# A change to a kernel

A Trainium2 kernel in Tile. Each change is traced through the code before it is run; then its result is given, and at the end why.

## The inputs

From the reference program:

~~~python
D_MODEL = 2048
BATCH = 1
SEQ = 1024
DEPTH = 1
HEAD_DIM = 128
N_Q_HEADS = 8
N_KV_HEADS = 2
GQA_GROUP = N_Q_HEADS // N_KV_HEADS
ATTN_WIDTH = N_Q_HEADS * HEAD_DIM
KV_WIDTH = N_KV_HEADS * HEAD_DIM
WINDOW = 128
BLOCK = 128
SPAN = BLOCK + 2 * WINDOW
N_BUCKETS = 32
MAX_DISTANCE = 128
POOL_SIZES = (2, 4, 8, 16)
N_POOL_GROUPS = len(POOL_SIZES)
POOL_WIDTH = D_MODEL // 2
POOL_GROUP_WIDTH = POOL_WIDTH // N_POOL_GROUPS
SPLIT_WIDTHS = (ATTN_WIDTH, KV_WIDTH, KV_WIDTH, ATTN_WIDTH, POOL_WIDTH, POOL_WIDTH)
SPLIT_POINTS = tuple(int(s) for s in np.cumsum(SPLIT_WIDTHS)[:-1])
IN_WIDTH = int(sum(SPLIT_WIDTHS))
N_BRANCHES = 2
EPS = 1e-6
NEG_INF = -1e30
kernel_name = "hybrid_swa_pool_gated_encoder"
_drawn_inputs = setup_inputs
def setup_inputs(seed: int = 0) -> dict:
    key = jax.random.key(seed)
    ks = jax.random.split(key, 18)
    D = D_MODEL
    nrm = lambda k, shape, s: jax.random.normal(k, shape, jnp.float32) * s
    return {
        "x": nrm(ks[0], (BATCH, SEQ, D), 1.0),
        "c": nrm(ks[1], (BATCH, D), 1.0),
        "rel_bias_table": nrm(ks[2], (N_BUCKETS, N_Q_HEADS), 0.5),
        "w_ada": nrm(ks[3], (DEPTH, D, 3 * D), 0.1 * D ** -0.5),
        "b_ada": nrm(ks[4], (DEPTH, 3 * D), 0.02),
        "pre_norm_g": 1.0 + nrm(ks[5], (DEPTH, D), 0.05),
        "post_norm_g": 1.0 + nrm(ks[6], (DEPTH, D), 0.05),
        "w_in": nrm(ks[7], (DEPTH, D, IN_WIDTH), D ** -0.5),
        "attn_sink": nrm(ks[8], (DEPTH, N_Q_HEADS), 0.5),
        "w_pool_group": nrm(ks[9], (DEPTH, N_POOL_GROUPS, POOL_GROUP_WIDTH, POOL_GROUP_WIDTH),
                            POOL_GROUP_WIDTH ** -0.5),
        "pool_scale": 1.0 + nrm(ks[10], (DEPTH, POOL_WIDTH), 0.1),
        "w_branch_attn": nrm(ks[11], (DEPTH, ATTN_WIDTH, D), ATTN_WIDTH ** -0.5),
        "w_branch_pool": nrm(ks[12], (DEPTH, POOL_WIDTH, D), POOL_WIDTH ** -0.5),
        "w_merge": nrm(ks[13], (DEPTH, D, N_BRANCHES * D), D ** -0.5),
        "b_merge": nrm(ks[14], (DEPTH, N_BRANCHES * D), 0.02),
        "w_out": nrm(ks[15], (DEPTH, D, D), D ** -0.5),
    }
def setup_inputs(seed=0):
    import zlib
    import numpy as np
    out = dict(_drawn_inputs(seed))
    spreads = {}
    factors = {'rel_bias_table': 8.0,
     'b_ada': 2.788,
     'pre_norm_g': 8.0,
     'post_norm_g': 8.0,
     'attn_sink': 8.0,
     'pool_scale': 8.0,
     'w_branch_attn': 5.722,
     'b_merge': 37.48}
    for name, (base, spread) in spreads.items():
        noise = np.random.default_rng([zlib.crc32(name.encode()), seed]).standard_normal(out[name].shape)
        drawn = base * np.exp(spread * noise) if base else spread * noise
        out[name] = __import__('jax').numpy.asarray(drawn.astype(out[name].dtype))
    for name, factor in factors.items():
        out[name] = (out[name] * factor).astype(out[name].dtype)
    return out
~~~

## The kernel

This version passes the check below. Parts that the changes do not touch are left out, as marked.

~~~python
import math
from collections import deque
from contextlib import ExitStack
import numpy as np
import concourse.bass as bass
import concourse.tile as tile
from concourse import mybir
from concourse.masks import make_identity
from concourse._compat import with_exitstack
F32 = mybir.dt.float32
F32R = mybir.dt.float32r
AF = mybir.ActivationFunctionType
# ... lines 13 to 16 left out
P = 128
S = 1024
D = 2048
KT = D // P
# ... lines 21 to 29 left out
COL_Q, COL_K, COL_V, COL_GA, COL_U, COL_GP = 0, 1024, 1280, 1536, 2560, 3584
HALF = KT // 2
SEEDED = ("z0", "z1")
MOVING = ("B11", "T3", "T2", "B21", "T4", "T1", "B22")
@with_exitstack
def encoder_layer(ctx: ExitStack, tc: tile.TileContext, x, c, table, w_ada, b_ada, pre_g,
# ... lines 36 to 42 left out
    def pool(name, bufs=1, **kw):
        return tc.tile_pool(name=name, bufs=bufs, reuse_waits="tile", **kw)
    const = ctx.enter_context(pool("const"))
    big = ctx.enter_context(pool("big", 56))
    wp = ctx.enter_context(pool("wpool"))
    dram = ctx.enter_context(tc.tile_pool(name="dram", bufs=1, space=DRAM))
    psum = ctx.enter_context(tc.tile_pool(name="psum", bufs=4, space=PSUM))
    cnt, pairs_, last_mm, last_lo, last_hi = [0], [0], [None], [None], [None]
    def uid(s):
        cnt[0] += 1
        return f"{s}_{cnt[0]}"
    def bank(tag, name="b"):
        return psum.tile([P, 512], F32, tag=tag, name=uid(name), bufs=1 if tag in SEEDED else 2)
    def slot(name, dt=F32R, shape=(P, 512)):
        return big.tile(list(shape), dt, tag="big", name=uid(name))
    def f32(ap):
        return ap.bitcast(F32)
    def split(hi, lo, src):
        last_hi[0] = nc.scalar.activation(hi, src, AF.Copy)
        return nc.vector.tensor_tensor(lo, src, f32(hi), ALU.subtract)
# ... lines 63 to 67 left out
    def add(o, a, b, eng=None):
        (eng or nc.vector).tensor_tensor(o, a, b, ALU.add)
    def sub(o, a, b, eng=None):
        (eng or nc.vector).tensor_tensor(o, a, b, ALU.subtract)
# ... lines 72 to 82 left out
    sc = const.tile([P, KT], F32, name="sc")
    modc = const.tile([P, 2, KT], F32, name="modc")
    rstd = const.tile([P, NB], F32, name="rstd")
    NIN = 4608
    KS = 4
    RAMP = 6
# ... lines 89 to 100 left out
    mt_d = {n: dram.tile([KS * P, 512], F32, name=f"mt_{n}") for n in ("T1", "T2", "T3", "T4")}
    def put(op, name, j, src):
        hi, lo = op[name][j] or (slot(f"{name}h"), slot(f"{name}l"))
        split(hi, lo, src)
        op[name][j] = (hi, lo)
    def new_op(n=4):
        return {m: [None] * n for m in MOVING}
    def pre_op(j, h1, h2, tmp):
        sub(h1[j][1], h1[j][1], h1[j][0])
        t2 = tmp()
        sub(t2, h2[j][1], h1[j][1])
        return t2
    def ktile(kh, j):
        return 2 * j + kh
    def load_raws(w, n0, row0, js):
        nj = len(js)
        r0 = row0 + ktile(0, js[0]) * P
        rows = w[r0:r0 + 2 * nj * P, n0:n0 + 256].rearrange("(j k p) n -> k p j n", k=2, p=P)
        if nj == 2:
            r = wp.tile([P, 2, 2, 256], F32, tag="raw", name=uid("raw"), bufs=4)
            halves = [r[:, 0], r[:, 1]]
        else:
            halves = [wp.tile([P, 4, 256], F32, tag="raw", name=uid("raw"), bufs=4) for _ in range(2)]
        for kh in range(2):
            load(halves[kh], rows[kh])
        return [[h[:, :, nt * P:(nt + 1) * P] for h in halves] for nt in range(2)]
    def load_parts(ev, part):
        parts = {}
        for blk in ("22", "21", "11", "12"):
            parts[blk] = ev.tile([P, 512], F32, tag="ev", name=uid("part"))
            load(parts[blk], part(blk))
        return parts
    def strassen(w, n0, row0, js, op, finish, part=None, raws=None, swap=False):
        nj = len(js)
        raws = raws or fetched.popleft()
        (a11, a12), (a21, a22) = raws
        parts = load_parts(evs[0], part) if callable(part) else part
        def prep(src):
            hi = wp.tile([P, nj, P], F32R, tag="whi", name=uid("whi"), bufs=4)
            lo = wp.tile([P, nj, P], F32R, tag="wlo", name=uid("wlo"), bufs=4)
            last_lo[0] = split(hi, lo, src)
            return hi, lo
        def product(wts, mov, ps, fresh=False):
            hi, lo = wts
            for n, (w_, m_) in enumerate(((hi, 0), (hi, 1), (lo, 0))):
                for i, j in enumerate(js):
                    last_mm[0] = nc.tensor.matmul(ps, w_[:, i], op[mov][j][m_],
                                                  start=fresh and i == 0 and n == 0,
                                                  stop=i == nj - 1 and n == 2, skip_group_check=True)
        def new(name):
            return evs[0].tile([P, 512], F32, tag="ev", name=uid(name))
        def read(name, blk, ps):
            t = new(name)
            if part is None or name == "u2":
                nc.scalar.activation(t, ps, AF.Copy)
                ps = t
            if part is not None:
                add(t, ps, parts[blk])
            return t
        def result(blk, ps):
            if part is None:
                finish(blk, ps, None, new("c"))
            else:
                finish(blk, ps, parts[blk], parts[blk])
        pairs_[0] += 1
        bx, bz, bv = bank("mm", "X"), bank(SEEDED[pairs_[0] % 2], "Z"), bank("mm", "V")
        product(prep(a11), "B11", bx, True)
        nc.scalar.activation(bz, bx, AF.Copy)
        yield
        s3 = wp.tile([P, nj, P], F32, tag="ws", name=uid("ws"))
        sub(s3, a11, a21)
        product(prep(s3), "T3", bv, True)
        p7 = read("p7", "22", bv)
        yield
        add(a21, a21, a22)
        sub(a11, a21, a11)
        product(prep(a11), "T2", bz)
        u2 = read("u2", "21", bz)
        yield
        product(prep(a12), "B21", bx)
        result("11", bx)
        sub(a12, a12, a11)
        yield
        def t4():
            product(prep(a22), "T4", bv)
            finish("21", bv, u2, u2)
        def t1():
            product(prep(a21), "T1", bz)
            u4 = new("u4")
            nc.scalar.activation(u4, bz, AF.Copy)
            add(p7, p7, u4)
            finish("22", None, None, p7)
        for f in (t1, t4) if swap else (t4, t1):
            f()
            yield
        product(prep(a12), "B22", bz)
        result("12", bz)
        yield
    def block(d, n0):
        def at(blk):
            r0 = n0 + (P if blk[0] == "2" else 0)
            s0 = 512 if blk[1] == "2" else 0
            return d[r0:r0 + P, s0:s0 + 512]
        return at
    def to_dram(dst):
        def finish(blk, ps, addend, res):
            if ps is not None and addend is None:
                nc.scalar.activation(res, ps, AF.Copy)
            elif ps is not None:
                add(res, ps, addend)
            store(dst(blk), res)
        return finish
    late, evs, fetched, wanted_w = [], [None], deque(), deque()
    def fetch_weights():
        if wanted_w:
            fetched.append(load_raws(*wanted_w.popleft(), range(4)))
    def flush():
        if late:
            next(late.pop())
    def run(gen, side=None, every=(0, 2, 4, 6), at=None, then=None, ahead=True):
        for i in range(7):
            if i == 2:
                flush()
            else:
                next(gen)
            for f in (then or {}).get(i, ()):
                f()
            if i == 3 and ahead:
                fetch_weights()
            if at and i == at[0]:
                at[1]()
            if side and i in every:
                placed(side.popleft())
        late.append(gen)
    def weight_of(n0):
        return (w_in, n0) if n0 < NIN else (w_merge, n0 - NIN)
# ... lines 237 to 241 left out
    evs[0] = ev = ev_ctx.enter_context(pool("ev1", 9, side="right"))
    early = ExitStack()
    ep = early.enter_context(pool("early", side="right"))
    rows = ev.tile([P, 512], F32, tag="ev", name="rows")[0:104, 0:P]
    for r0, src in ((0, c[0]), (16, b_ada[0, 0:D]), (32, b_ada[0, D:2 * D]),
                    (48, pre_g[0]), (64, b_merge[0]), (96, pool_scale[0])):
        n = src.shape[0] // P
        side_load(rows[r0:r0 + n, :], src.rearrange("(r p) -> r p", p=P))
# ... lines 250 to 252 left out
    pr = bank("at")
    nc.tensor.transpose(pr[:, 0:104], rows, ident[0:104, 0:104])
    nc.vector.tensor_copy(cols, pr[:, 0:104])
    nc.scalar.activation(sc, cols[:, 0:16], AF.Silu)
    scz = xa2.tile([P, KT, 32], F32, name="scz")
    nc.vector.memset(scz, 0.0)
    nc.vector.tensor_copy(scz[:, :, 0], sc)
    XT = [rp.tile([P, HALF, 512], F32, name=f"XT{s}") for s in range(2)]
    xts = {}
    def fetch_rows_of_x(s):
        for si in range(4 * s, 4 * s + 4):
            for q in range(4):
                xts[si, q] = slot("xt", F32)
                (nc.scalar.dma_start if si < 2 and q % 2 else load)(xts[si, q], x[si * P:(si + 1) * P, q * 512:(q + 1) * 512])
    junk = [bank("at", "junk") for _ in range(2)]
    def norm_rows(si):
        ssq = ep.tile([P, 8], F32, tag="ssq", name=f"ssq{si}", bufs=4)
        for q in range(4):
            xt = xts[si, q]
            if q % 2 == 0:
                nc.scalar.activation(junk[0], xt, AF.Square, accum_out=ssq[:, q:q + 1])
            else:
                nc.vector.scalar_tensor_tensor(junk[1], xt, 1.0, xt, op0=ALU.mult, op1=ALU.mult,
                                               accum_out=ssq[:, q:q + 1])
        nc.vector.tensor_reduce(ssq[:, 4:5], ssq[:, 0:4], op=ALU.add, axis=AX.X)
        nc.scalar.activation(ssq[:, 5:6], ssq[:, 4:5], AF.Sqrt, bias=eps_t, scale=1.0 / D)
        nc.vector.reciprocal(rstd[:, si:si + 1], ssq[:, 5:6])
        for q in range(2):
            xt = xts[si, q]
            if q == 0:
                nc.vector.tensor_scalar(xt, xt, rstd[:, si:si + 1], None, op0=ALU.mult)
            else:
                nc.scalar.activation(xt, xt, AF.Copy, scale=rstd[:, si:si + 1])
            pt = bank(("mm", SEEDED[si % 2])[q], "XT1")
            for j in range(4):
                nc.tensor.transpose(pt[:, j * P:(j + 1) * P], xt[:, j * P:(j + 1) * P], ident)
            dst = XT[si // 4][:, 4 * q:4 * q + 4, (si % 4) * P:(si % 4 + 1) * P]
            src = pt.rearrange("p (k t) -> p k t", k=4)
            if q == 0:
                nc.vector.tensor_copy(dst, src)
            else:
                nc.scalar.activation(dst, src, AF.Copy)
    def ada_cols(kc, m, g, n=512):
        return w_ada[kc * P:(kc + 1) * P, g * D + m * n:g * D + (m + 1) * n]
    last_pm = [None]
    def mod_columns(m, acc, n=512):
        nk = n // P
        pm = bank("at", "PM")
        for g in range(2):
            for k in range(nk):
                last_pm[0] = nc.tensor.matmul(pm[:, nk * g + k:nk * g + k + 1],
                                              acc[:, g, k * P:(k + 1) * P], ones, start=True, stop=True)
        ks = slice(nk * m, nk * m + nk)
        add(modc[:, :, ks], pm[:, 0:2 * nk].rearrange("p (g k) -> p g k", g=2),
            cols[:, 16:48].rearrange("p (g k) -> p g k", g=2)[:, :, ks])
        nc.vector.scalar_tensor_tensor(modc[:, 1, ks], modc[:, 1, ks], 1.0,
                                       cols[:, 48 + nk * m:48 + nk * m + nk], op0=ALU.add, op1=ALU.mult)
    def new_acc():
        return xa2.tile([P, 2, 512], F32, tag="acc", name=uid("acc"))
    def ada_slots(m, queue):
        tiles = []
        for kc in range(KT):
            tiles.append(slot("ada", F32, (P, 2, 256)))
            queue(tiles[kc], w_ada[kc * P:(kc + 1) * P, 0:2 * D].rearrange("p (g n) -> p g n", g=2)
                  [:, :, m * 256:(m + 1) * 256])
        return tiles
    def modulation(m, tiles):
        pv = []
        def step(b):
            if b == 0:
                pv.extend(bank("sc", "GEMV")[:, 0:256] for _ in range(2))
            with ExitStack() as order:
                order.enter_context(tc.manual_schedule(engines={mybir.EngineType.PE}))
                for g in range(2):
                    for kc in range(4 * b, 4 * b + 4):
                        r = kc % 4 * 32
                        nc.tensor.matmul(pv[g][r:r + 32, :], scz[:, kc, :], tiles[kc][:, g], start=b == 0,
                                         stop=b == 3, tile_position=(0, r))
            if b == 3:
                acc = new_acc()[:, :, 0:256]
                nc.scalar.activation(acc[:, 0], pv[0], AF.Copy)
                nc.vector.tensor_copy(acc[:, 1], pv[1])
                mod_columns(m, acc, 256)
        return [lambda b=b: step(b) for b in range(4)]
    def modulation_steps(m):
        st_ = {}
        def step(kc):
            if kc == 0:
                st_["acc"] = new_acc()
            if kc == KT:
                mod_columns(m, st_["acc"])
                return
            acc = st_["acc"]
            at = xa.tile([P, 2, 512], F32, tag="xa", name=uid("ada"))
            for g in range(2):
                side_load(at[:, g], ada_cols(kc, m, g))
            if kc == 0:
                nc.vector.tensor_scalar(acc, at, sc[:, 0:1], None, op0=ALU.mult)
            else:
                nc.vector.scalar_tensor_tensor(acc, at, sc[:, kc:kc + 1], acc, op0=ALU.mult, op1=ALU.add)
        return [lambda kc=kc: step(kc) for kc in range(KT + 1)]
    def modulate(eng, t, k):
        a, b = modc[:, 1, k:k + 1], modc[:, 0, k:k + 1]
        if eng is nc.scalar:
            eng.activation(t, t, AF.Identity, scale=a, bias=b)
        else:
            eng.tensor_scalar(t, t, a, b, op0=ALU.mult, op1=ALU.add)
    op = new_op()
    PAIRS = (NIN + 2 * D) // 256
    ORDER = ([COL_K, COL_V] + [b + i * 256 for i in range(4) for b in (COL_Q, COL_GA)]
             + [b + i * 256 for i in range(4) for b in (COL_U, COL_GP)]
             + [NIN + i * 256 for i in range(16)])
    def claim(js):
        for j in js:
            for name in MOVING:
# ... lines 368 to 392 stand in the diff
            s_()
    fetch_rows_of_x(0)
    fetch_rows_of_x(1)
    ada = [ada_slots(0, load)]
# ... lines 397 to 418 stand in the diff
        for n, f in enumerate(modulation(m, ada[m])):
            side[g0 + (m - 1) * n] = f
        for n, f in enumerate(fill_steps(m)):
            side[f0 + 2 * n] = f
    def ramp_pair(jj, i, parts, at):
        w, n0 = weight_of(ORDER[i])
        dst = block(part_d, ORDER[i]) if jj else block(ramp_d[i], 0)
# ... lines 426 to 433 stand in the diff
    parts = {}
    for i in range(RAMP):
        ramp_pair(0, i, None, (4, lambda: parts.update({0: load_parts(ev, block(ramp_d[0], 0))}))
                  if i == RAMP - 1 else None)
    assert not side
    ramp.close()
    pev = ramp.enter_context(pool("rampev", 6))
    for i in range(RAMP):
        ramp_pair(1, i, parts[i], (3, lambda i=i: parts.update({i + 1: load_parts(pev, block(ramp_d[i + 1], 0))}))
                  if i < RAMP - 1 else None)
    flush()
    ramp.close()
    xa = mid.enter_context(pool("xa", 5))
    i = RAMP
    def pass1(n, side, every=(0, 2, 4, 6), then=None):
        nonlocal i
        for m in range(n):
            w, n0 = weight_of(ORDER[i])
            run(strassen(w, n0, 0, range(4), op, to_dram(block(part_d, ORDER[i]))),
                side, every, None, then if m == n - 1 else None)
            i += 1
    gate_ctx = ExitStack()
    gp = gate_ctx.enter_context(pool("gatep"))
    gacc = gp.tile([P, D], F32, name="gacc")
    def gate_step(kc, q):
        qs = slice(q * 1024, (q + 1) * 1024)
        at = xa.tile([P, 1024], F32, tag="xa", name=uid("gada"))
        side_load(at, w_ada[kc * P:(kc + 1) * P, 2 * D + q * 1024:2 * D + (q + 1) * 1024])
        if kc == 0:
            nc.vector.tensor_scalar(gacc[:, qs], at, sc[:, 0:1], None, op0=ALU.mult)
        else:
            nc.vector.scalar_tensor_tensor(gacc[:, qs], at, sc[:, kc:kc + 1], gacc[:, qs],
                                           op0=ALU.mult, op1=ALU.add)
    tab = gp.tile([33, NH], F32, name="tab")
    lines = {}
    def fetch_lines():
        nc.gpsimd.memset(tab, 1.0)
        side_load(tab[0:32, :], table)
        lines["oh"] = ev.tile([P, 512], F32, tag="ev", name="oh")[0:33, :]
        side_load(lines["oh"], onehot)
    def bias_lines():
        oh = lines["oh"]
        pb = bank("sc")
        nc.tensor.matmul(pb[0:NH, :], tab, oh, start=True, stop=True)
        bl = ev.tile([P, 512], F32, tag="ev", name="bl")[0:NH, :]
        nc.scalar.activation(bl, pb[0:NH, :], AF.Copy)
# ... lines 480 to 484 left out
    def gate_columns():
        pg = bank("at")
# ... lines 487 to 489 left out
    def gate_row():
        pt = bank("at")
        nc.tensor.transpose(pt[0:KT, 0:P], gcol, ident)
        add(grow[:, 2], pt[0:KT, 0:P], grow[:, 0])
# ... lines 494 to 498 left out
    def weight_sums(n, tile_):
        q, j = n // 4, n % 4
        r0, n0 = (q // 2 * 8 + 2 * j) * P, q % 2 * 512
        t = [[tile_() for _ in range(2)] for _ in range(2)]
        for k in range(2):
            for h_ in range(2):
                side_load(t[k][h_], w_out[r0 + k * P:r0 + (k + 1) * P, h_ * 1024 + n0:h_ * 1024 + n0 + 512])
        def sums():
            (a11, a21), (a12, a22) = t
            sub(a21, a11, a21)
            sub(a22, a22, a21)
            add(a11, a11, a22)
            sub(a12, a12, a22)
            for n, s_ in enumerate((a11, a21, a12, a22)):
                side_store(ws_d[q][j * P:(j + 1) * P, n * 512:(n + 1) * 512], s_)
        return sums
    def with_sums(steps, first, stride, ns, tile_):
        got = {}
        def begin(f, n):
            got[n] = weight_sums(n, tile_)
            f()
        def end(f, n):
            f()
            got.pop(n)()
        for i_, n in enumerate(ns):
            a, b = first + i_ * stride, first + i_ * stride + 3
            steps[a] = lambda f=steps[a], n=n: begin(f, n)
# ... lines 526 to 528 left out
    steps += [lambda kc=kc, q=q: gate_step(kc, q) for q in range(2) for kc in range(KT)]
# ... lines 530 to 535 left out
    side = deque(with_sums(steps, 14, 6, range(9), in_ring))
    side.extend((gate_columns, gate_row))
    side.insert(9, bias_lines)
    side[3] = lambda f=side[3]: (f(), fetch_gate_row(), fetch_lines())
# ... lines 540 to 545 left out
    evs[0] = ev = ev_ctx.enter_context(pool("ev1b", 6, side="right"))
    mid = ExitStack()
    sp = mid.enter_context(pool("src"))
    H = [sp.tile([P, HALF, 512], F32, name=f"H{s}") for s in range(2)]
    h = {HALF + k: [H[s][:, k] for s in range(2)] for k in range(HALF)}
    def x_tile():
        return sp.tile([P, 512], F32, tag="xt2", name=uid("xt"), bufs=8)
# ... lines 553 to 557 left out
    def turn_x(si, q, xt):
        with tc.issue_after(last_hi[0].ins):
            nc.scalar.activation(xt, xt, AF.Copy, scale=rstd[:, si:si + 1])
        pt = bank("sc")
        for j in range(4):
            nc.tensor.transpose(pt[:, j * P:(j + 1) * P], xt[:, j * P:(j + 1) * P], ident)
        nc.scalar.activation(H[si // 4][:, 4 * q:4 * q + 4, (si % 4) * P:(si % 4 + 1) * P],
                             pt.rearrange("p (k t) -> p k t", k=4), AF.Copy)
    held, AHEAD = {}, 5
    def x_step(n):
        if n < 2 * NB:
            held[n] = fetch_x(n // 2, n % 2)
        if n >= AHEAD:
            turn_x((n - AHEAD) // 2, n % 2 ^ AHEAD % 2, held.pop(n - AHEAD))
    steps = [lambda n=n: x_step(n) for n in range(2 * NB + AHEAD)]
    steps += [lambda k=k, s=s: modulate((nc.scalar, nc.vector)[s], h[k][s], k) for k in h for s in range(2)]
    h1, h2 = ({j: h[HALF + ktile(kh, j)] for j in range(4)} for kh in range(2))
    t2 = {}
    def pre(j):
        t2[j] = pre_op(j, h1, h2, x_tile)
    steps += [lambda j=j: pre(j) for j in range(4)]
    every = (0, 1, 3, 4, 6)
    steps += [lambda: None] * (len(every) * (PAIRS - i) - len(steps))
    side = deque(with_sums(steps, 2 * NB + 1, 4, range(9, 16), x_tile))
    def put_all(o, name, h1, h2, t2):
        for j in range(4):
            src = {"B11": h1[j][0], "T3": h1[j][0], "T2": t2[j], "B21": h2[j][0], "T4": h2[j][0],
                   "T1": h1[j][1], "B22": h2[j][1]}[name]
            put(o, name, j, src)
            if name == "B11":
                sub(h1[j][0], t2[j], h1[j][0])
            elif name == "B21":
                sub(h2[j][0], h2[j][0], t2[j])
    def refill(*h):
        o = new_op()
        part_of = lambda *names: [lambda n=n: put_all(o, n, *h) for n in names]
        return o, {4: part_of("B11")}, part_of("T3", "T2"), {0: part_of("B21"), 1: part_of("T4"),
                                                             3: part_of("T1"), 5: part_of("B22")}
    op2, ahead, before, among = refill(h1, h2, t2)
    pass1(PAIRS - i, side, every, ahead)
    assert not side
    all_of(before)
    op = op2
    pidx = [0]
    side = deque()
    def next_pair(every=(0, 1, 3, 4, 6), then=None):
        n = ORDER[pidx[0]]
        w, n0 = weight_of(n)
        run(strassen(w, n0, HALF * P, range(4), op, to_dram(block(proj_d, n)),
                     block(part_d, n)), side, every, None, then)
        pidx[0] += 1
    next_pair(then=among)
    mid.close()
    for _ in range(3):
        next_pair()
    with pool("attn") as ap:
        kv = {}
        def take_kv(kvh, what, halves=(0, 1)):
            if 0 in halves:
                kv[what] = tuple(ap.tile([P, S], F32R, tag=what + n, name=uid(what)) for n in ("hi", "lo"))
            hi, lo = kv[what]
            col = (COL_K if what == "k" else COL_V) + kvh * P
            for s in halves:
                sl = slice(s * 512, (s + 1) * 512)
                raw = ap.tile([P, 512], F32, tag="raw", name=uid("kvr"), bufs=2)
                load(raw, proj_d[col:col + P, sl])
                src = raw
                if what == "v":
                    src = bank("at")
                    for j in range(4):
                        nc.tensor.transpose(src[:, j * P:(j + 1) * P], raw[:, j * P:(j + 1) * P], ident)
                split(hi[:, sl], lo[:, sl], src)
        qraw, q, bt, g, pr, pv = {}, {}, {}, {}, {}, {}
        LAG_T, LAG_V = 1, 2
        UNITS = [(hp, j) for hp in range(NH // 2) for j in range(NB)]
        def fetch_q(u):
            hp, j = UNITS[u]
            for e in range(2):
# ... lines 636 to 639 left out
                qraw[e] = ap.tile([P, 512], F32, tag="raw", name=uid("qr"), bufs=2)
                load(qraw[e], proj_d[COL_Q + h * P:COL_Q + (h + 1) * P, j * P:j * P + 512])
        def split_q(e):
            hi = ap.tile([P, 512], F32R, tag=f"qhi{e}", name=uid("qhi"))
            lo = ap.tile([P, 512], F32R, tag=f"qlo{e}", name=uid("qlo"))
            nc.scalar.activation(hi, qraw[e], AF.Copy, scale=P ** -0.5)
            nc.vector.scalar_tensor_tensor(lo, qraw[e], P ** -0.5, f32(hi), op0=ALU.mult, op1=ALU.subtract)
            q[e] = hi, lo
# ... lines 648 to 657 left out
        def scores(u, e):
# ... lines 659 to 663 left out
            sps = bank("sc", "SCORE")[:, 0:n * P]
# ... lines 665 to 667 left out
            p = ap.tile([P, SPAN], F32, tag="p", name=uid("p"), bufs=3)[:, 0:n * P]
            m = ap.tile([P, 4], F32, tag="m", name=uid("m"), bufs=4)
            off = P if j == 0 else 0
            nc.vector.tensor_tensor_reduce(out=p, in0=sps, in1=bt[e][:, off:off + n * P],
                                           scale=-1.0, scalar=nsink_t[:, h:h + 1], op0=ALU.add,
                                           op1=ALU.min, accum_out=m[:, 1:2])
            nc.scalar.activation(p, p, AF.Exp, bias=m[:, 1:2], scale=-1.0, accum_out=m[:, 2:3])
            nc.scalar.activation(m[:, 3:4], sink_t[:, h:h + 1], AF.Exp, bias=m[:, 1:2])
            add(m[:, 2:3], m[:, 2:3], m[:, 3:4])
            nc.vector.reciprocal(m[:, 3:4], m[:, 2:3])
            nc.scalar.activation(p, p, AF.Copy, scale=m[:, 3:4])
            pr[u, e] = p
        def turn(u, e):
            _, n = blk(UNITS[u][1])
            if e == 0:
                pv[u] = [ap.tile([P, 3, 2, P], F32R, tag=f"pp{i}", name=uid("pp")) for i in range(2)]
            p = pr.pop((u, e))
            pt = bank("at", "PT")
            for i in range(n):
                nc.tensor.transpose(pt[:, i * P:(i + 1) * P], p[:, i * P:(i + 1) * P], ident)
            split(pv[u][0][:, 0:n, e], pv[u][1][:, 0:n, e], pt[:, 0:n * P].rearrange("p (b q) -> p b q", b=n))
        def values(u):
            hp, j = UNITS[u]
            b0, n = blk(j)
            (vhi, vlo), (phi, plo) = kv["v"], pv.pop(u)
            po = bank("at", "PV")[:, 0:2 * P]
# ... lines 694 to 730 left out
        while side:
            next_pair()
    PAD = 8
    with pool("pool") as pp:
        pooled, sil = {}, {}
        def window(g, w, j):
# ... lines 737 to 743 left out
            while n < w:
                nxt = pp.tile([P, S + 2 * PAD], F32, tag="win", name=f"win{i}_{n}", bufs=2)
                d0, d1 = (1, 0) if n == 1 else (n // 2, n // 2)
                lo_, hi_ = lo_ + d0, hi_ - d1
                add(nxt[:, lo_:hi_], cur[:, lo_ - d0:hi_ - d0], cur[:, lo_ + d1:hi_ + d1])
# ... lines 749 to 756 left out
            hi = pp.tile([P, S], F32R, tag="phi", name=f"phi{i}", bufs=2)
            lo = pp.tile([P, S], F32R, tag="plo", name=f"plo{i}", bufs=2)
            split(hi, lo, win)
            pooled[i] = (hi, lo)
        wg = {}
        def mix(g, j):
            i = 2 * g + j
            if j == 0:
# ... lines 765 to 768 left out
                split(gh, gl, raw)
# ... lines 770 to 775 left out
            for s in range(2):
                sl = slice(s * 512, (s + 1) * 512)
                ps = bank("at")
                for k in range(2):
                    hi, lo = pooled[2 * g + k]
                    nc.tensor.matmul(ps, gh[:, k, wn], hi[:, sl], start=k == 0, stop=False)
                    nc.tensor.matmul(ps, gh[:, k, wn], lo[:, sl], start=False, stop=False)
                    nc.tensor.matmul(ps, gl[:, k, wn], hi[:, sl], start=False, stop=k == 1)
                nc.vector.scalar_tensor_tensor(sg[:, sl], ps, cols[:, 96 + i:97 + i], sg[:, sl],
                                               op0=ALU.mult, op1=ALU.mult)
            store(yp_d[i * P:(i + 1) * P, :], sg)
        for g, w in enumerate(POOLS):
            for j in range(2):
                side.append(lambda g=g, w=w, j=j: window(g, w, j))
            for j in range(2):
                side.append(lambda g=g, j=j: mix(g, j))
        while side:
            next_pair((2, 5))
    ysrc = ExitStack()
    sp = ysrc.enter_context(pool("ysrc"))
    def y_steps(yd, store_to):
        def get(k, s):
            t = sp.tile([P, 512], F32, tag="y", name=uid("y"), bufs=16)
            load(t, yd[k * P:(k + 1) * P, s * 512:(s + 1) * 512])
            h1, h2, _ = store_to
            (h1, h2)[k % 2].setdefault(k // 2, []).append(t)
        def pre(j):
            h1, h2, t2 = store_to
            t2[j] = pre_op(j, h1, h2, lambda: sp.tile([P, 512], F32, tag="tf", name=uid("tf"), bufs=4))
        return [lambda k=k, s=s: get(k, s) for k in range(8) for s in range(2)] + \
# ... lines 806 to 813 stand in the diff
        o = new_op()
        fill = lambda n: [lambda: put_all(o, n, *h)]
        return o, {4: fill("B11"), 5: fill("T3"), 6: fill("T2")}, fill("B21") + fill("T4") + fill("T1") + fill("B22")
    op2, ahead, before = early_fill(*ys[0])
    next_pair(then=ahead)
    flush()
    ev_ctx.close()
    ev_ctx = ExitStack()
    evs[0] = ev = ev_ctx.enter_context(pool("ev3", 6, side="right"))
    for b, w in enumerate((w_ba, w_bp)):
        op = op2
        all_of(before)
        if b == 0:
            side.extend(y_steps(yp_d, ys[1]))
        else:
            ysrc.close()
            ev_ctx.close()
            ev_ctx = ExitStack()
            evs[0] = ev = ctx.enter_context(pool("ev4", 4, side="right"))
            mr = ctx.enter_context(pool("mraw", 4 * KS, side="right"))
            m_t, mt2 = {}, []
            for _ in range(2):
                t = mr.tile([P, 2, 512], F32, tag="raw2", name=uid("mt"), bufs=2)
                mt2 += [t[:, 0], t[:, 1]]
            op_m = new_op(KS)
            def merged_sums(j):
                sub(m_t[2 * j, 1], m_t[2 * j, 1], m_t[2 * j, 0])
                sub(mt2[j], m_t[2 * j + 1, 1], m_t[2 * j, 1])
        gates = {}
        def fetch_gate(i, blk, b=b):
            gt = ev.tile([P, 512], F32, tag="gt", name=uid("gt"), bufs=4)
# ... lines 845 to 849 left out
        for _ in range(4):
            fetch_gate(*wanted.popleft())
        for i in range(8):
            def finish(blk, ps, addend, res, gates=gates, i=i, b=b):
                gt = gates.pop((i, blk))
                if ps is not None and addend is None:
                    nc.vector.tensor_tensor(res, ps, gt, ALU.mult)
                else:
                    if ps is not None:
                        add(res, ps, addend)
                    nc.vector.tensor_tensor(res, res, gt, ALU.mult)
                if b == 0:
                    store(block(mp_d, i * 256)(blk), res)
                else:
                    if i < KS:
                        dst = mr.tile([P, 512], F32, tag="mraw", name=uid("mr"))
                        m_t[2 * i + (blk[0] == "2"), int(blk[1]) - 1] = dst
                    else:
                        dst = ev.tile([P, 512], F32, tag="pv", name=uid("pv"), bufs=2)
                    load(dst, block(mp_d, i * 256)(blk))
                    add(dst, dst, res)
                    if i >= KS:
                        store(block(m_d, i * 256)(blk), dst)
                    elif blk == "12":
                        merged_sums(i)
                if wanted:
                    fetch_gate(*wanted.popleft())
            if b == 1 and i == 7:
                side.extend([lambda: None] * 3)
                side.extend(lambda j=j: put(op_m, "B11", j, m_t[2 * j, 0]) for j in range(KS))
            ahead = None
            if b == 0 and i == 7:
                op2, ahead, before = early_fill(*ys[1])
            run(strassen(w, i * 256, 0, range(4), op, finish), side,
                (0, 2, 4) if b == 0 else range(7), None, ahead)
# ... lines 885 to 889 left out
    PRODUCTS = (("B11", "a11"), ("T2", "s2"), ("B21", "a12"), ("T3", "s3"), ("T1", "s1"), ("T4", "a22"),
                ("B22", "s4"))
    BLOCKS = (0, 1, 3, 2)
    ORDERS = [PRODUCTS] * 3 + [tuple(PRODUCTS[n] for n in (0, 2, 1, 3, 5, 4, 6))]
    SUMS = ("s1", "s3", "s4", "s2")
    SETS = (("sc", "sc", "at", "at"), ("mm", "mm", *SEEDED))
    queue = deque((q, w) for n, q in enumerate(BLOCKS) for _, w in ORDERS[n])
    loaded, ready = deque(), deque()
    def load_wo():
# ... lines 899 to 901 left out
        tiles = []
        for g in range(0, KS, 2):
            r = wp.tile([P, 2, 512], F32, tag="raw", name=uid("wr"), bufs=4)
            if name[0] == "a":
                r0, n0 = (q // 2 * 8 + 2 * g) * P, (int(name[1]) - 1) * 1024 + q % 2 * 512
                load(r, w_out[r0:r0 + 4 * P, n0:n0 + 512]
# ... lines 908 to 911 left out
            tiles += [r[:, 0], r[:, 1]]
        loaded.append(tiles)
    def prep_wo():
        if not loaded:
            return
        ws = []
        for src in loaded.popleft():
            if len(queue) + len(loaded) == 1:
                hi, lo = slot("whi"), slot("wlo")
            else:
                hi = wp.tile([P, 512], F32R, tag="whi", name=uid("whi"), bufs=4)
                lo = wp.tile([P, 512], F32R, tag="wlo", name=uid("wlo"), bufs=4)
            split(hi, lo, src)
            ws.append((hi, lo))
        ready.append(ws)
    def product(mov, banks, fresh, by_rows=False, prepare=True):
        ws = ready.popleft()
# ... lines 929 to 931 left out
        for t, j in order:
            hi, lo = op[mov][j]
            wh, wl = ws[j]
            ts_ = slice(t * P, (t + 1) * P)
            for n, (m_, w_) in enumerate(((hi, wh), (hi, wl), (lo, wh))):
                nc.tensor.matmul(banks[t], m_[:, ts_], w_, start=fresh and j == 0 and n == 0,
                                 stop=j == KS - 1 and n == 2, skip_group_check=True)
        if prepare:
            prep_wo()
    def four(tag, bufs=4):
        return [ev.tile([P, 512], F32, tag=tag, name=uid(tag), bufs=bufs) for _ in range(4)]
    def at_rows(d, blk, t, i):
        r0, n0 = (int(blk[1]) - 1) * 512 + t * P, (int(blk[0]) - 1) * (d.shape[1] // 2) + i * 512
        return d[r0:r0 + P, n0:n0 + 512]
    def out_sums(i, banks, fetch_op, keep=None):
        bx, bz = banks
        def tiles(tag):
            return four(tag) if keep is None else [mslot("po") for _ in range(4)]
# ... lines 950 to 954 left out
        def copied(name, ps):
            for t in range(4):
                r = ev.tile([P, 512], F32, tag="pv", name=uid("c"), bufs=2) if keep is None else mslot("po")
                nc.scalar.activation(r, ps[t], AF.Copy)
                done(name, t, r)
        def summed(name, r, ps):
            for t in range(4):
                add(r[t], ps[t], r[t])
                done(name, t, r[t])
        product("B11", bx, True)
        for t in range(4):
            nc.scalar.activation(bz[t], bx[t], AF.Copy)
        fetch_op(0)
        product("T2", bz, False)
        u2 = tiles("ev")
        for t in range(4):
            nc.scalar.activation(u2[t], bz[t], AF.Copy)
        fetch_op(1)
        product("B21", bx, False)
        copied("11", bx)
        fetch_op(2)
        product("T3", bz, False)
        u3 = tiles("gt")
        for t in range(4):
            nc.scalar.activation(u3[t], bz[t], AF.Copy)
        fetch_op(3)
        product("T1", bx, True)
        summed("22", u3, bx)
        fetch_op(4)
        product("T4", bz, False)
        copied("21", bz)
        fetch_op(5)
        product("B22", bx, False)
        summed("12", u2, bx)
        fetch_op(6)
    def put_first(n):
        if n == 0:
            for j in range(KS):
                put(op, "B21", j, m_t[2 * j + 1, 0])
# ... lines 994 to 998 left out
    def later_sums(j):
        b = [[mslot("lm") for _ in range(2)] for _ in range(2)]
        t2 = mslot("lt")
# ... lines 1002 to 1052 left out
        junk = ev.tile([P, 512], F32, tag="pv", name=uid("jk"), bufs=2)
# ... lines 1054 to 1065 left out
    def opening(banks, r12, then):
        bx, bz = banks
        product("B11", bx, True)
        for t in range(4):
            nc.scalar.activation(bz[t], bx[t], AF.Copy)
        then()
        product("T2", bz, False)
        seeded(bz, r12)
        product("B21", bx, False)
    def ev_tile(tag):
        return ev.tile([P, 512], F32, tag=tag, name=uid("po"), bufs=4)
    bx, bz = new_banks(2)
# ... lines 1078 to 1105 left out
    bx, bz = new_banks(3)
# ... lines 1107 to 1188 left out
~~~

## The check

Each version is built for the chip and then run in the instruction-level simulator with its race detector on. The run must end, and the outputs must be finite and agree with the reference within bounds. A version can fail by a data race, a semaphore race, a deadlock, NaN or inf, wrong values, a read of memory that it has not written, or a refusal by the build. The simulator fills memory that was never written with NaN and refuses most reads of bytes that still belong to an earlier tile. Tile gives a tile its slot at its first write; tiles of one tag take their slots in the order in which the code first writes them, while other ready work may be reordered; a deadlock over slots is found when the kernel is built.

## Change 1, to the kernel above

~~~diff
--- before.py
+++ after.py
@@ -368,25 +368,31 @@
                 op[name][j] = slot(f"{name}h"), slot(f"{name}l")
                 for t in op[name][j]:
                     nc.gpsimd.memset(f32(t)[:, 0:1], 0.0)
+    def tiles_of(j):
+        return [[XT[s][:, ktile(kh, j)] for s in range(2)] for kh in range(2)]
+    def difference(j):
+        (b11, b12), _ = tiles_of(j)
+        sub(b12, b12, b11)
     def fill_steps(j):
-        (b11, b12), (b21, b22) = [[XT[s][:, ktile(kh, j)] for s in range(2)] for kh in range(2)]
+        (b11, b12), (b21, b22) = tiles_of(j)
         k1, k2 = ktile(0, j), ktile(1, j)
         t2 = []
         def begin():
-            modulate(nc.scalar, b11, k1)
+            modulate(nc.vector, b11, k1)
+            nc.scalar.activation(b12, b12, AF.Copy, scale=modc[:, 1, k1:k1 + 1])
+            modulate(nc.vector, b22, k2)
             put(op, "B11", j, b11)
-            modulate(nc.vector, b12, k1)
-            modulate(nc.vector, b22, k2)
-            modulate(nc.scalar, b21, k2)
         def sums():
             t2.append(rp.tile([P, 512], F32, tag="tf", name=uid("tf"), bufs=2))
-            sub(b12, b12, b11)
             sub(t2[0], b22, b12)
             sub(b11, t2[0], b11)
+        def third():
+            modulate(nc.scalar, b21, k2)
+            put(op, "T2", j, t2[0])
         def fourth():
             put(op, "B21", j, b21)
             sub(b21, b21, t2[0])
-        return [begin, sums, lambda: put(op, "T3", j, b11), lambda: put(op, "T2", j, t2[0]), fourth,
+        return [begin, sums, lambda: put(op, "T3", j, b11), third, fourth,
                 lambda: put(op, "T4", j, b21), lambda: put(op, "T1", j, b12), lambda: put(op, "B22", j, b22)]
     def all_of(steps):
         for s_ in steps:
@@ -397,22 +403,105 @@
     for si in range(NB):
         norm_rows(si)
     early.close()
+    difference(0)
     claim((0,))
+    raws = [load_raws(*weight_of(ORDER[0]), 0, (0, 1))]
     ada.append(ada_slots(1, load))
     claim((1,))
-    raws = [load_raws(*weight_of(ORDER[i]), 0, (0, 1)) for i in range(3)]
+    first_w = [slot("wf") for _ in range(3)]
+    raws += [load_raws(*weight_of(ORDER[i]), 0, (0, 1)) for i in (1, 2)]
     mark = const.tile([P, 1], F32, name="mark")
     come = ada[1][KT - 3][:, 0, 0:1]
     with tc.issue_after(nc.gpsimd.tensor_tensor(mark, come, come, ALU.add).ins):
         ada += [ada_slots(m, side_load) for m in (2, 3)]
-    for m in range(2):
-        all_of(modulation(m, ada[m]))
-        if m == 1:
-            with tc.issue_after(last_pm[0].ins):
-                for tag in SEEDED * 5:
-                    hi = op["B11"][0][0]
-                    nc.tensor.matmul(bank(tag, "OPEN"), hi[:, 0:P], hi, start=True, stop=True)
-        all_of(fill_steps(m))
+    all_of(modulation(0, ada[0]))
+    all_of(fill_steps(0))
+    for j in (1, 2, 3):
+        difference(j)
+    def opening_pair(finish):
+        (a11, a12), (a21, a22) = raws[0]
+        def prep(src):
+            hi = wp.tile([P, 2, P], F32R, tag="whi", name=uid("whi"), bufs=4)
+            lo = wp.tile([P, 2, P], F32R, tag="wlo", name=uid("wlo"), bufs=4)
+            last_lo[0] = split(hi, lo, src)
+            return hi, lo
+        def prep_slot(src):
+            t = first_w.pop(0)
+            hi, lo = (t[:, k * 256:(k + 1) * 256].rearrange("p (j n) -> p j n", j=2) for k in range(2))
+            split(hi, lo, src)
+            return hi, lo
+        def third(wts, mov, ps, j, start=False, stop=False):
+            hi, lo = wts
+            for n, (w_, m_) in enumerate(((hi, 0), (hi, 1), (lo, 0))):
+                last_mm[0] = nc.tensor.matmul(ps, w_[:, j], op[mov][j][m_], start=start and n == 0,
+                                              stop=stop and n == 2, skip_group_check=True)
+        pairs_[0] += 1
+        bx, bz, bv = bank("mm", "X"), bank(SEEDED[pairs_[0] % 2], "Z"), bank("mm", "V")
+        bw = bank(SEEDED[1 - pairs_[0] % 2], "W")
+        wts = {"B11": prep(a11)}
+        s3 = wp.tile([P, 2, P], F32, tag="ws", name=uid("ws"))
+        sub(s3, a11, a21)
+        wts["T3"] = prep(s3)
+        add(a21, a21, a22)
+        sub(a11, a21, a11)
+        wts["T2"] = prep(a11)
+        wts["B21"] = prep(a12)
+        sub(a12, a12, a11)
+        for name, src in (("T4", a22), ("T1", a21), ("B22", a12)):
+            wts[name] = prep_slot(src)
+        m1, f1 = modulation(1, ada[1]), fill_steps(1)
+        with tc.manual_schedule(engines={mybir.EngineType.PE}):
+            m1[0]()
+            third(wts["B11"], "B11", bx, 0, True)
+            m1[1]()
+            third(wts["T3"], "T3", bv, 0, True)
+            third(wts["T2"], "T2", bz, 0, True)
+            third(wts["B21"], "B21", bw, 0, True)
+            m1[2]()
+            m1[3]()
+            for _ in range(6):
+                hi = op["B11"][0][0]
+                nc.tensor.matmul(bank("sc", "OPEN"), hi[:, 0:P], hi, start=True, stop=True)
+        f1[0]()
+        third(wts["B11"], "B11", bx, 1, stop=True)
+        c11 = ev.tile([P, 512], F32, tag="ev", name=uid("c"))
+        nc.scalar.activation(c11, bx, AF.Copy)
+        f1[1]()
+        add(bz, bz, c11)
+        yield
+        f1[2]()
+        third(wts["T3"], "T3", bv, 1)
+        p7 = ev.tile([P, 512], F32, tag="ev", name=uid("p7"))
+        nc.scalar.activation(p7, bv, AF.Copy)
+        yield
+        f1[3]()
+        third(wts["T2"], "T2", bz, 1)
+        u2 = ev.tile([P, 512], F32, tag="ev", name=uid("u2"))
+        nc.scalar.activation(u2, bz, AF.Copy)
+        yield
+        f1[4]()
+        third(wts["B21"], "B21", bw, 1, stop=True)
+        finish("11", bw, c11, c11)
+        yield
+        f1[5]()
+        third(wts["T4"], "T4", bv, 0)
+        third(wts["T4"], "T4", bv, 1, stop=True)
+        finish("21", bv, u2, u2)
+        yield
+        f1[6]()
+        third(wts["T1"], "T1", bz, 0)
+        third(wts["T1"], "T1", bz, 1)
+        u4 = ev.tile([P, 512], F32, tag="ev", name=uid("u4"))
+        nc.scalar.activation(u4, bz, AF.Copy)
+        add(p7, p7, u4)
+        finish("22", None, None, p7)
+        yield
+        f1[7]()
+        third(wts["B22"], "B22", bz, 0)
+        third(wts["B22"], "B22", bz, 1, stop=True)
+        c12 = ev.tile([P, 512], F32, tag="ev", name=uid("c"))
+        finish("12", bz, None, c12)
+        yield
     claim((2, 3))
     side = deque([lambda: None] * (7 * RAMP))
     for m, g0, f0 in ((2, 10, 14), (3, 19, 27)):
@@ -426,8 +515,8 @@
         ahead = jj * RAMP + i + 3
         if ahead < 2 * RAMP:
             raws.append(load_raws(*weight_of(ORDER[ahead % RAMP]), 0, ((0, 1), (2, 3))[ahead // RAMP]))
-        run(strassen(w, n0, 0, (2 * jj, 2 * jj + 1), op, to_dram(dst), parts, raws[jj * RAMP + i]),
-            side, range(7), at, ahead=jj * RAMP + i == 2 * RAMP - 1)
+        run(strassen(w, n0, 0, (2 * jj, 2 * jj + 1), op, to_dram(dst), parts, raws[jj * RAMP + i])
+            if jj + i else opening_pair(to_dram(dst)), side, range(7), at, ahead=jj * RAMP + i == 2 * RAMP - 1)
     wanted_w.extend((*weight_of(n0), 0) for n0 in ORDER[RAMP:])
     wanted_w.extend((*weight_of(n0), HALF * P) for n0 in ORDER)
     wanted_w.extend((w, n * 256, 0) for w in (w_ba, w_bp) for n in range(8))
@@ -806,8 +895,9 @@
             [lambda j=j: pre(j) for j in range(4)]
     ys = [({}, {}, {}), ({}, {}, {})]
     side.extend(y_steps(ya_d, ys[0]))
+    print("pairs left", PAIRS - pidx[0])
     while side:
-        next_pair(range(7))
+        next_pair((0, 1, 3, 4, 6))
     while pidx[0] < PAIRS - 1:
         next_pair()
     def early_fill(*h):
~~~

### Trace

1. The diff, in order.
   - `difference(j)` does b12 -= b11 in `XT`. `fill_steps` scales that difference, moves `modulate` calls between engines and puts b21 into `third`.
   - `load_raws` for pair 0 moves earlier. `first_w` adds three `slot("wf")` handles of tag "big".
   - `modulation(1)` and `fill_steps(1)` leave the prologue for `opening_pair`. The OPEN matmuls go from z0/z1 to "sc".
   - `opening_pair` is a new generator using "mm" ×2, z1, z0, "sc", "at", tags whi, wlo, ws and ev, and the three "big" tiles.
   - `run` takes `opening_pair` when `jj + i` is 0.
   - A `print` is added, and the y-phase `every` goes from 7 to 5 steps per pair.

2. Modulation arithmetic. Before, b12 became (a·b12+b) − (a·b11+b) = a·(b12−b11). Now `difference` subtracts first and `scale=modc[:, 1, k1:k1 + 1]` multiplies by a. For j=0 the subtraction is traced before `all_of(fill_steps(0))`; for 1, 2, 3 it is traced before their fills, so b11 is still raw. `put(op, "B11", j, b11)` precedes `sub(b11, t2[0], b11)`. b21 is modulated in `third` before `fourth` reads it. The values agree apart from rounding.

3. Pair algebra. bx = B11 over j 0 and 1, and c11 copies it. bz holds T2 of j=0, then `add(bz, bz, c11)` gives B11 + T2₀. It has one PSUM input and an fp32 output, legal on VectorE. Does T2₁ accumulate onto it? The PSUM page of the Trainium skill says VectorE writes leave the written bits as they are. T2₀ had `start` at n == 0, so its bits are set over all 512 columns, and T2₁ adds. u2 = B11+T2, 11 = bw + c11, 21 = T3+T4+u2, 22 = p7+u4 and 12 = the final bz. All match `strassen`.

4. PSUM slots. `pairs_[0]` becomes 1, so bz is z1 and bw is z0. bw is last read in the fourth step; pair 2 takes z0 as its own Z. "sc" holds two GEMV banks, both copied before PM is computed, and then six OPEN tiles rotate through them. "at" takes PM. No bank tag is asked for more than it can free here.

5. Yields. `run` calls `next` at i = 0, 1, 3, 4, 5, 6, and the flush takes the seventh. `opening_pair` yields seven times (11-seed, T3, T2, 11, 21, 22, 12). The count matches.

6. Weight buffers. B11, T3, T2 and B21 use four whi and four wlo, exactly `bufs=4`. The other three go to `prep_slot`: hi at columns 0..255 and lo at 256..511 of a 512-wide F32R tile, each viewed as [P, 2, 128]. The shapes fit. "raw" holds three tiles plus the one fetched ahead, four in all.

7. When do the three "wf" tiles get their slots? `first_w = [slot("wf") for _ in range(3)]` sits between `claim((1,))` and `ada_slots` 2 and 3, but it writes nothing. The first write is `split(hi, lo, src)` in `prep_slot`, within the generator body. A generator body runs only at `next(gen)` inside `run`, in the loop `for i in range(RAMP)`. The line `claim((2, 3))` stands before that loop.

8. First writes of tag "big" (56 slots) in code order:
   - xt: 8 × 4 = 32.
   - ada 0: 16.
   - `claim((0,))`: 7 names × 2 = 14.
   - ada 1: 16.
   - `claim((1,))`: 14.
   - ada 2 and ada 3: 32.
   - `claim((2, 3))`: 28, each really written by `nc.gpsimd.memset(f32(t)[:, 0:1], 0.0)`.
   - wf: 3.

9. Occupancy at the last two entries. xt and ada 0 are gone after the norms and `modulation(0)`. ada 1 goes after `m1[3]`, whose matmuls and copies need no wf tile. ada 2 and 3 go after their modulations in `side`. The claimed tiles are 14 + 14 + 28 = 56, the whole pool. First writes within a tag keep code order, so wf number 1 takes its slot only after the 56th claimed tile has taken one. It then needs one of the 56 to be released.

10. Can a claimed tile be released without wf? They are the operands `op[mov][j]`. Those of j = 0, 1 are read by all six jj = 0 ramp pairs, those of j = 2, 3 by the jj = 1 pairs, and all of them by every `pass1` pair with `range(4)`. No slot goes back before these readers are done.

11. Can the later pairs get ahead of the opening one? Its `third(wts["T4"], "T4", bv, 0)` needs the first wf tile. Until then bv keeps one of the two "mm" banks. The next pair may take bx's freed bank for its X, but its V needs bv's bank, which is released only after T4 and `finish("21", bv, u2, u2)`. So the second pair cannot do its T3 product, and the `pass1` readers never finish. The circle is: wf waits for a release of an op tile, that release waits for later pairs, they wait for bv, and bv waits for wf.

12. Would the fifty-six claims simply fail to fill, leaving a gap for wf? No. If `claim((2, 3))` has not finished, wf is still behind it in tag order. Either state keeps wf waiting. The early position of the `slot("wf")` calls would help only if slots were given at the call.

13. Remaining places. `manual_schedule` is entered inside another for the same engine; whether it nests cannot be settled from the printed lines. The y phase has 16 + 4 = 20 steps; at 5 per pair that takes four pairs instead of three, and how many pairs are left depends on omitted lines. The `print` touches no data.

14. Weighing. Arithmetic, banks, yields and shapes hold. The slot order of "big" does not: three tiles first written after a claim that fills all 56 slots, with their consumers in front of every release. This is certain on every schedule and is expected to be met while the kernel is built, as a deadlock over slots. The nesting and the pair count remain lesser, unproved risks.

Verdict before the run: it deadlocks (chance of passing: 5 in 100).

### Result

The version deadlocked.

~~~text
DeadlockException: Deadlock detected!
Tile raw_212_893 (needed by I-894, InstDMACopy from kernel.py::125) is waiting for a slot of tag 'raw' of pool 'wpool' (bufs=4); all of that tag's slots are held by raw_116_508, raw_117_511, raw_183_717, raw_82_442.
Tile V_215_898 (needed by I-916, InstMatmult from kernel.py::147) is waiting for a slot of tag 'mm' of pool 'psum' (bufs=2); all of that tag's slots are held by V_186_722, X_213_896.
Tile ws_271_1197 (needed by I-1198, InstTensorTensor from kernel.py::71) is waiting for a slot of tag 'ws' of pool 'wpool' (bufs=1); all of that tag's slots are held by ws_244_1067.
Tile whi_245_1069 (needed by I-1071, InstActivation from kernel.py::61) is waiting for a slot of tag 'whi' of pool 'wpool' (bufs=4); all of that tag's slots are held by whi_219_912, whi_231_987, whi_233_1010, whi_242_1051.
Tile T2h_159_669 (needed by I-671, InstMemset from kernel.py::370) is waiting for a slot of tag 'big' of pool 'big' (bufs=56); all of that tag's slots are held by B11h_155_661, B11h_68_414, B11h_99_477, B11l_100_478, B11l_156_662, B11l_69_415, B21h_105_489, B21h_74_426, B21l_106_490, B21l_75_427, B22h_111_501, B22h_80_438, B22l_112_502, B22l_81_439, T1h_109_497, T1h_78_434, T1l_110_498, T1l_79_435, T2h_103_485, T2h_72_422, T2l_104_486, T2l_73_423, T3h_101_481, T3h_157_665, T3h_70_418, T3l_102_482, T3l_158_666, T3l_71_419, T4h_107_493, T4h_76_430, T4l_108_494, T4l_77_431, ada_126_532, ada_127_5 [cut]
If the tiles on a line above must be live at the same time, raise bufs= for their tag or give some of them another tag.
  line 1275, in kernel: with tile.TileContext(nc) as tc:
~~~

## Trying a fix

Steps 7 to 11 found it. V_186_722 is the opening pair's bv, which V_215_898 awaits; T2h_159_669 shows `claim((2, 3))` stuck in "big", ahead of the unwritten wf tiles. The holder list is cut. The wf tiles need a first write before `ada_slots` 2 and 3.

~~~diff
--- before.py
+++ after.py
@@ -410,4 +410,6 @@
     claim((1,))
     first_w = [slot("wf") for _ in range(3)]
+    for t in first_w:
+        nc.gpsimd.memset(f32(t)[:, 0:1], 0.0)
     raws += [load_raws(*weight_of(ORDER[i]), 0, (0, 1)) for i in (1, 2)]
     mark = const.tile([P, 1], F32, name="mark")
~~~

`claim((0,))`, ada 1, `claim((1,))` and wf take 14 + 16 + 14 + 3 = 47 of 56 slots, before ada 2. Opening T4, T1 and B22 need only j = 0 and 1, so wf is released without the later claims. With ada 2 and 3 the demand is 63 after ada 1 goes, so seven loads wait for wf or for ada 2's first eight tiles, neither needing ada 3. Tracing finished, so nesting and pair count got through; a masked race or numeric fault remains possible. Chance of passing: 84 in 100.

The patched version passed the check.

The pass confirms that an early first write for the three wf tiles removes the deadlock, with `claim((2, 3))` left where it was; the patched version was not run on a chip. The patch cures the fault. The three wf tiles now take their "big" slots ahead of ada 2 and 3, so up to three more of those loads may have to wait for a release. The code suggests another place: `claim((2, 3))` traced after the opening pair's last wf readers.

## Why change 1 failed

Tag "big" gives slots in order of first write, as the statement of the check says; a handle from `slot("wf")` reserves nothing. Before the change the first pair went through `strassen`, whose weights rotate through whi and wlo. It needed no "big" tile first written after `claim((2, 3))`, so the claims could wait for ada tiles without holding it up.

On a chip. The build stops while the instructions are being ordered, so no program exists and nothing reaches a chip.

The trace in hindsight. The forecast of a deadlock was right, by the true cause. Steps 7, 8 and 11 decided it and hold for the gate on wf and the "mm" link. Step 14 is false in "three tiles first written after a claim that fills all 56 slots": the claim stopped at its fifth tile, with 32 claimed tiles held and the other 24 slots likely with ada tiles. Step 12 had covered that state, though not what holds the ada tiles. The first link of step 11's circle, "wf waits for a release of an op tile", belongs to the full state; in the run wf waited behind the claims. The patched version keeps the nested `manual_schedule` and the y-phase edit of step 13 and passed, so neither fails the check.

To carry over. When a slot handle is taken early but first written in a later generator body, place it in its tag's order by that first write, and count what later claims in the same tag hold before it and whether their release waits on it.
